# A change to a kernel

A Trainium2 kernel in Tile. Each change is traced through the code before it is run; then its result is given, and at the end why.

## The inputs

From the reference program:

~~~python
D_MODEL = 1024
BATCH = 1
SEQ = 1024
DEPTH = 2
N_MIXERS = 2
N_MLSTM_LAYERS = (DEPTH + N_MIXERS - 1) // N_MIXERS
N_ATTN_LAYERS = DEPTH // N_MIXERS
MLSTM_HEADS = 4
MLSTM_QK_DIM = D_MODEL // (2 * MLSTM_HEADS)
MLSTM_V_DIM = D_MODEL // MLSTM_HEADS
MLSTM_CHUNK = 128
MLSTM_N_GATES = 4 * MLSTM_HEADS
MLSTM_IN_WIDTH = 2 * MLSTM_HEADS * MLSTM_QK_DIM + 2 * D_MODEL + MLSTM_N_GATES
FGATE_BIAS_LO = 3.0
FGATE_BIAS_HI = 6.0
ATTN_HEAD_DIM = 64
ATTN_Q_HEADS = D_MODEL // ATTN_HEAD_DIM
ATTN_KV_HEADS = 4
ATTN_GROUP = ATTN_Q_HEADS // ATTN_KV_HEADS
WINDOW = 128
ATTN_BLOCK = 128
ATTN_IN_WIDTH = (ATTN_Q_HEADS + 2 * ATTN_KV_HEADS) * ATTN_HEAD_DIM
ROPE_THETA = 10000.0
D_FF = -(-(8 * D_MODEL) // (3 * 256)) * 256
EPS = 1e-6
kernel_name = "bidir_mlstm_swa_hybrid_trunk"
_drawn_inputs = setup_inputs
def setup_inputs(seed: int = 0) -> dict:
    key = jax.random.key(seed)
    ks = jax.random.split(key, 16)
    f32 = jnp.float32
    def w(k, shape, fan_in):
        return jax.random.normal(k, shape, f32) * (fan_in ** -0.5)
    x = jax.random.normal(ks[0], (BATCH, SEQ, D_MODEL), f32)
    positions = jnp.broadcast_to(jnp.arange(SEQ, dtype=jnp.int32), (BATCH, SEQ))
    norm_mix_w = 1.0 + 0.02 * jax.random.normal(ks[1], (DEPTH, D_MODEL), f32)
    norm_ffn_w = 1.0 + 0.02 * jax.random.normal(ks[2], (DEPTH, D_MODEL), f32)
    norm_final_w = 1.0 + 0.02 * jax.random.normal(ks[3], (D_MODEL,), f32)
    mlstm_w_in = w(ks[4], (N_MLSTM_LAYERS, D_MODEL, MLSTM_IN_WIDTH), D_MODEL)
    fbias = jnp.linspace(FGATE_BIAS_LO, FGATE_BIAS_HI, MLSTM_HEADS, dtype=f32)
    base = jnp.stack([jnp.zeros_like(fbias), fbias, jnp.zeros_like(fbias), fbias], axis=0)
    mlstm_b_gate = (base[None] + 0.1 * jax.random.normal(ks[5], (N_MLSTM_LAYERS, 4, MLSTM_HEADS), f32)
                    ).reshape(N_MLSTM_LAYERS, MLSTM_N_GATES)
    mlstm_norm_w = 1.0 + 0.02 * jax.random.normal(ks[6], (N_MLSTM_LAYERS, D_MODEL), f32)
    mlstm_w_out = w(ks[7], (N_MLSTM_LAYERS, D_MODEL, D_MODEL), D_MODEL)
    attn_w_in = w(ks[8], (N_ATTN_LAYERS, D_MODEL, ATTN_IN_WIDTH), D_MODEL)
    attn_sink = 0.5 * jax.random.normal(ks[9], (N_ATTN_LAYERS, ATTN_Q_HEADS), f32)
    attn_w_out = w(ks[10], (N_ATTN_LAYERS, ATTN_Q_HEADS * ATTN_HEAD_DIM, D_MODEL), ATTN_Q_HEADS * ATTN_HEAD_DIM)
    ffn_w_in = w(ks[11], (DEPTH, D_MODEL, 2 * D_FF), D_MODEL)
    ffn_w_out = w(ks[12], (DEPTH, D_FF, D_MODEL), D_FF)
    return {"x": x, "positions": positions, "norm_mix_w": norm_mix_w, "norm_ffn_w": norm_ffn_w,
            "norm_final_w": norm_final_w, "mlstm_w_in": mlstm_w_in, "mlstm_b_gate": mlstm_b_gate,
            "mlstm_norm_w": mlstm_norm_w, "mlstm_w_out": mlstm_w_out, "attn_w_in": attn_w_in,
            "attn_sink": attn_sink, "attn_w_out": attn_w_out, "ffn_w_in": ffn_w_in,
            "ffn_w_out": ffn_w_out}
def setup_inputs(seed=0):
    import zlib
    import numpy as np
    out = dict(_drawn_inputs(seed))
    spreads = {}
    factors = {'norm_ffn_w': 2.905,
     'norm_final_w': 8.987,
     'mlstm_norm_w': 4.691,
     'attn_sink': 64.0,
     'attn_w_in': 2.725,
     'attn_w_out': 2.731}
    for name, (base, spread) in spreads.items():
        noise = np.random.default_rng([zlib.crc32(name.encode()), seed]).standard_normal(out[name].shape)
        drawn = base * np.exp(spread * noise) if base else spread * noise
        out[name] = __import__('jax').numpy.asarray(drawn.astype(out[name].dtype))
    for name, factor in factors.items():
        out[name] = (out[name] * factor).astype(out[name].dtype)
    return out
~~~

## The kernel

This version passes the check below. Parts that the changes do not touch are left out, as marked.

~~~python
import math
from contextlib import ExitStack, contextmanager
from fractions import Fraction
import numpy as np
import concourse.bass as bass
import concourse.tile as tile
from concourse import mybir
from concourse._compat import with_exitstack
from concourse.masks import make_identity
F32 = mybir.dt.float32
F32R = mybir.dt.float32r
I32 = mybir.dt.int32
# ... lines 13 to 16 left out
P = 128
S = 1024
D = 1024
KT = D // P
HALF = 512
NH = 4
DV = 256
VX = DV + 2
NC = 8
DFF = 2816
NF = DFF // P
EPS = 1e-6
NEG = -3.0e38
SLAB = 2 * S
# ... lines 31 to 37 stand in the diff
MAGIC = 12582912.0
TWO_PI = 6.283185307179586
def _pieces(n, bits):
    rest = Fraction("6.28318530717958647692528676655900576839433879875021164194988918461563281257")
    out = []
    for _ in range(n):
        step = Fraction(2) ** (math.floor(math.log2(float(rest))) - bits + 1)
        q = (rest / step).__floor__() * step
# ... lines 46 to 51 stand in the diff
        m()
        while n < len(fill) * (i + 1) // len(main):
            fill[n]()
            n += 1
def three(pairs):
    return [(l[a], r[b]) for a, b in ((0, 0), (0, 1), (1, 0)) for l, r in pairs]
class Pair:
    def __init__(self, tiles):
        self.tiles = tiles
    def __getitem__(self, key):
        rows, cols = key
        a, b = cols.start or 0, cols.stop or SLAB
# ... lines 64 to 66 left out
class Trunk:
    def __init__(self, ctx, tc, h):
# ... lines 69 to 72 left out
        self.sl = pool("sl", N_UNITS)
        dram = ctx.enter_context(tc.tile_pool(name="keep", bufs=1, space=DRAM))
        self.ykeep = [dram.tile([P, SLAB], F32, name=f"ykeep{i}") for i in range(6)]
        self.hkeep = [[[dram.tile([P, S], F32, name=f"hkeep{i}_{p}_{j}") for j in range(4)] for p in range(NP)] for i in range(2)]
        self.gkeep = dram.tile([4, NH, S], F32, name="gkeep")
        self.xkeep = [dram.tile([P, S], F32, name=f"xkeep{d}") for d in range(KT)]
# ... lines 79 to 83 left out
        self.tiles = self.feed(self.sources())
    def nm(self, s):
        self.n += 1
        return f"{s}_{self.n}"
    @contextmanager
    def phase(self, name, n_t2, banks, spare=0):
        tc = self.tc
        with tc.tile_pool(name=name, bufs=2) as tmp:
            with tc.tile_pool(name=name + "p", bufs=2, space=PSUM) as ps:
                self.tmp, self.n_t2, self.ps, self.banks, self.spare = tmp, n_t2, ps, banks, spare
# ... lines 94 to 99 stand in the diff
        return self.tmp.tile(shape, dtype, name=self.nm(tag), tag=tag, bufs=bufs)
    def t2(self, dtype=F32):
        return self.t([P, HALF], dtype, "t2", self.n_t2)
    def bank(self, tag):
        return self.ps.tile([P, HALF], F32, name=self.nm(tag), tag=tag, bufs=self.banks[tag])
    def setup(self):
        nc, c = self.nc, self.const
        self.nw = c.tile([P, 6, KT], F32, name="nw")
# ... lines 108 to 116 left out
    def sources(self):
        h = self.h
        cols = lambda src: [src[:, o:o + D] for o in range(0, src.shape[-1], D)]
        out = [h["m_gate"]]
        for u in range(3 * NH):
            out += cols(h["m_in"][u])
        for u in range(4):
            out += cols(h["m_out"][u])
        ffn = [[], []]
        for i in range(2):
# ... lines 127 to 134 stand in the diff
        for u in range(4):
            att += cols(h["a_out"][u])
        return out + ffn[0] + att + ffn[1]
    def feed(self, srcs):
        def load(i):
# ... lines 140 to 147 stand in the diff
        yield
        for j in range(1, AHEAD):
            load(j)
        for i in range(len(srcs)):
            load(i + AHEAD)
            yield ready.pop(0)
# ... lines 154 to 160 stand in the diff
            nc.scalar.activation(hi[:, c], r[:, c], AF.Copy)
            (nc.vector if fast else nc.gpsimd).tensor_tensor(lo[:, c], r[:, c], hi[:, c].bitcast(F32), op=ALU.subtract)
        return hi, lo
    def w(self, fast=False):
        return self.cut_tiles.pop() if self.cut_tiles else self.cut(fast=fast)
# ... lines 166 to 171 stand in the diff
    def split_scaled(self, hi, lo, src, scale):
        self.nc.scalar.activation(hi, src, AF.Copy, scale=scale)
        self.nc.vector.scalar_tensor_tensor(
            lo, src, scale, hi.bitcast(F32), op0=ALU.mult, op1=ALU.subtract
        )
    def mm3(self, out, pairs, start=True, stop=True):
        jobs = three(pairs)
        for i, (l, r) in enumerate(jobs):
# ... lines 180 to 183 left out
    def product(self, pairs, done, n, rows=P, cols=HALF, bank="mm"):
        st = {}
        def part(i):
            if i == 0:
                p = pairs()
                st["ps"] = self.bank(bank)[:rows, :cols]
# ... lines 190 to 197 left out
    def load_x(self, src):
        self.x = [self.unit(name="x") for _ in range(KT)]
        for half in range(2):
            o = slice(half * HALF, (half + 1) * HALF)
            for d in range(KT):
                self.nc.sync.dma_start(self.x[d][:, o], src[d][:, o])
    def keep_x(self, d):
        self.nc.scalar.dma_start(self.xkeep[d], self.x[d])
# ... lines 206 to 209 left out
    def norm_begin(self, which, kind="plain"):
        self.which = which
        self.seen = [0, 0]
        self.kind = kind
        self.R = self.const.tile([P, S], F32, name=self.nm("R"), tag="R", bufs=1)
        self.rcol = self.const.tile([P, NC], F32, name=self.nm("rcol"), tag="rcol", bufs=1)
        if kind == "plain":
            self.hn = [[None] * KT for _ in range(2)]
        if kind == "forms":
            self.forms = []
# ... lines 220 to 227 left out
    def norm_square(self, d, half):
# ... lines 229 to 235 left out
        sq = self.t2()
        nc.scalar.activation(sq, x, AF.Square)
        eng = nc.vector if n == KT - 1 else nc.gpsimd
        eng.tensor_tensor(acc, acc, sq, op=ALU.add)
    def norm_split_row(self, d):
        for i, name in enumerate(("hnh", "hnl")):
            self.hn[i][d] = self.unit(F32R, name)
        self.split_scaled(self.hn[0][d], self.hn[1][d], self.x[d], self.nw[:, self.which, d:d + 1])
    def norm_square_row(self, d):
        nc = self.nc
        if not self.seen[0]:
            nc.scalar.activation(self.R, self.x[d], AF.Square)
        else:
            sq = self.unit(name="sq")
            nc.scalar.activation(sq, self.x[d], AF.Square)
            nc.vector.tensor_tensor(self.R, self.R, sq, op=ALU.add)
        self.seen = [n + 1 for n in self.seen]
    def norm_direct(self, half):
        nc = self.nc
        V, G = nc.vector, nc.gpsimd
        a, b = (self.slab() for _ in range(2))
        for d in range(KT):
# ... lines 258 to 261 left out
            else:
                G.tensor_tensor(sq, x, x, op=ALU.mult)
        V.tensor_tensor(a[:, :S], a[:, :S], b[:, :S], op=ALU.add)
        G.tensor_tensor(a[:, S:], a[:, S:], b[:, S:], op=ALU.add)
# ... lines 266 to 269 left out
    def norm_add(self, d, half):
        if self.kind == "plain":
            self.norm_split(d, half)
        self.norm_square(d, half)
    def norm_forms(self, i):
        nc = self.nc
        V, A, G = nc.vector, nc.scalar, nc.gpsimd
        xa, xb = self.x[i], self.x[i + 4]
        wa, wb = (self.nw[:, self.which, d:d + 1] for d in (i, i + 4))
        lo_, hi_ = slice(0, HALF), slice(HALF, S)
        f1 = self.unit(F32R, "f1")
        self.split_scaled(f1[:, lo_], f1[:, hi_], xa[:, lo_], wa)
# ... lines 282 to 298 stand in the diff
            "t1": two(f12, lo_), "t2": two(f12, hi_), "t3": two(f34, lo_), "t4": two(f34, hi_),
        })
    def rsqrt(self, out, ss, n, tag, w):
        nc = self.nc
        v = self.t([P, w], F32, tag + "v", 2)
        g = self.t([P, w], F32, tag + "g", 2)
        nc.vector.tensor_scalar(v, ss, 1.0 / n, EPS, op0=ALU.mult, op1=ALU.add)
        nc.gpsimd.tensor_tensor(out, v, self.mhalf[:, :w], op=ALU.pow)
        for _ in range(2):
# ... lines 308 to 310 left out
    def norm_sums(self, half):
        nc = self.nc
        pss = self.bank("mx")
# ... lines 314 to 319 left out
    def spread(self, t, n):
        nc = self.nc
        hi, lo = (self.t2(F32R)[:, :n] for _ in range(2))
        for j in range(n // P):
            o = slice(j * P, (j + 1) * P)
            r = self.rcol[:, t // P + j:t // P + j + 1]
            nc.vector.tensor_scalar(hi[:, o], self.ident, r, None, op0=ALU.mult)
            nc.vector.scalar_tensor_tensor(
                lo[:, o], self.ident, r, hi[:, o].bitcast(F32), op0=ALU.mult, op1=ALU.subtract
            )
        rb = self.bank("mx")[:, :n]
        nc.tensor.matmul(rb, lhsT=self.ones_r, rhs=hi, start=True, stop=False)
        nc.tensor.matmul(rb, lhsT=self.ones_r, rhs=lo, start=False, stop=True)
# ... lines 333 to 336 left out
    def last_add(self, d, t, n, po):
# ... lines 338 to 344 left out
        sq = self.t2()[:, :n]
        nc.scalar.activation(sq, x, AF.Square)
        if d < KT - 1:
# ... lines 348 to 361 left out
    def last_out(self, t, n):
# ... lines 363 to 373 left out
        for k in range(KT):
# ... lines 375 to 379 left out
    def norm_end(self):
        sums = lambda: [self.norm_sums(half) for half in range(2)]
        rows = lambda: [self.norm_rows(half) for half in range(2)]
        self.pending = [sums, rows]
    def settle(self):
        if self.pending:
            self.pending.pop(0)()
    def Rv(self, half):
        return self.R[:, half * HALF:(half + 1) * HALF]
    def dense_pairs(self, w, half, m=P):
        hi, lo = w
        return [((hi[:, k * m:(k + 1) * m], lo[:, k * m:(k + 1) * m]), self.hnv(k, half)) for k in range(KT)]
    def dense(self, w, half, m=P, bank="mm"):
        box = []
        for f in self.product(lambda: self.dense_pairs(w, half, m), box.append, 1, rows=m, bank=bank):
            f()
        return box[0]
    def v_parts(self, done):
        st = {}
        def part(c, j, n, i):
# ... lines 400 to 402 left out
            if j == 0 and i == 0:
                st[c] = self.bank("mm")[:, :DV]
            w = st["w"][j]
            pairs = []
            for k in range(4):
                x, e = self.hnv(4 * j + k, half), k * DV
                pairs.append(((x[0][:, o:o + P], x[1][:, o:o + P]), (w[0][:, e:e + DV], w[1][:, e:e + DV])))
            jobs = three(pairs)
# ... lines 411 to 414 left out
                )
            if j == 1 and i == n - 1:
                done(c, st[c])
        order = [(0, 0), (1, 0), (0, 1), (1, 1)] + [(c, j) for c in range(2, NC) for j in range(2)]
        return [lambda c=c, j=j, i=i: part(c, j, 2, i) for c, j in order for i in range(2)]
    def left(self, m=HALF):
# ... lines 421 to 452 stand in the diff
        for k, f in enumerate(forms):
            c = slice(k * P, (k + 1) * P)
            l, r = out[left], f[right]
            for a, b in ((0, 0), (0, 1), (1, 0)):
                self.nc.tensor.matmul(
# ... lines 458 to 492 stand in the diff
        A, V = self.nc.scalar, self.nc.vector
        seven = lambda *args, **kw: self.seven(cur, forms, *args, **kw)
        roll = list(roll)
        rolled = lambda: roll.pop(0)() if roll else None
        st = {}
        pa = st["a"] = self.bank("mm")
        seven(pa, "a11", "b11")
        p1 = st["p1"] = self.t2()
        A.activation(p1, pa, AF.Copy)
        rolled()
        pe = st["e"] = self.bank("mm")
        seven(pe, "s4", "b22")
        more()
        seven(pa, "a12", "b21", start=False)
        rolled()
        pb = st["b"] = self.bank("mm")
        seven(pb, "s2", "t2")
        self.settle()
        u2 = st["u2"] = self.t2()
        V.tensor_tensor(u2, pb, p1, op=ALU.add)
        pc = st["c"] = self.bank("mm")
        seven(pc, "s1", "t1")
        rolled()
        self.settle()
        taken[0](st)
        more()
        seven(pb, "s3", "t3", start=False)
        u3 = st["u3"] = self.t2()
        V.tensor_tensor(u3, pb, p1, op=ALU.add)
        taken[1](st)
        more()
        pd = st["d"] = self.bank("mm")
        seven(pd, "a22", "t4")
        rolled()
        taken[2](st)
        more()
    def ffn_up(self, i, side=()):
        nc = self.nc
        V, A, G = nc.vector, nc.scalar, nc.gpsimd
# ... lines 532 to 538 stand in the diff
            roll = ()
# ... lines 540 to 549 stand in the diff
                V.tensor_tensor(u2, st["c"], u2, op=ALU.add)
                g0 = st["g0"] = self.t2()
                V.tensor_tensor(g0, st["a"], R0, op=ALU.mult)
                A.activation(g0, g0, AF.Silu)
                G.tensor_tensor(g0, g0, R0, op=ALU.mult)
                V.tensor_tensor(u2, st["e"], u2, op=ALU.add)
                V.tensor_tensor(u2, u2, R1, op=ALU.mult)
                A.activation(u2, u2, AF.Silu)
                G.tensor_tensor(u2, u2, R1, op=ALU.mult)
            def two(st):
                c22 = self.t2()
                V.tensor_tensor(c22, st["c"], st["u3"], op=ALU.add)
                V.tensor_tensor(hs[:, hi_], st["u2"], c22, op=ALU.mult)
            def three_(st):
                u3 = st["u3"]
                V.tensor_tensor(u3, st["d"], u3, op=ALU.add)
                V.tensor_tensor(hs[:, lo_], st["g0"], u3, op=ALU.mult)
            self.strassen(cur, forms, more, roll, (one, two, three_))
# ... lines 568 to 575 stand in the diff
                V.tensor_tensor(t34[:, lo_], hs[:, hi_], ha[:, hi_], op=ALU.subtract)
                V.tensor_tensor(t34[:, hi_], hs[:, lo_], t12[:, hi_], op=ALU.subtract)
                nc.scalar.dma_start(self.hkeep[i][p][3], t34)
            for _ in range(2):
                next(side, None)
            cur = nxt
        self.cur = cur
    def ffn_down(self, i, which, final=False):
# ... lines 584 to 639 stand in the diff
        for j, (t, n) in enumerate(parts):
            for e, d in enumerate(D_ORDER):
                if j == 0:
                    ws.append(self.w())
                    if e + 1 < KT:
                        self.ahead()
                w = ws[e]
                po = self.bank("mm")[:, :n]
                jobs = []
                for k, f in enumerate(hs):
                    c = slice(k * P, (k + 1) * P)
                    jobs += three([((w[0][:, c], w[1][:, c]), tuple(h[:, t:t + n] for h in f))])
                for a, (l, r) in enumerate(jobs):
                    nc.tensor.matmul(po, lhsT=l, rhs=r, start=a == 0, stop=a == len(jobs) - 1)
                self.last_add(d, t, n, po)
                if j and e == 0:
                    self.last_sums(*parts[j - 1])
                if j and e == 2:
                    self.last_out(*parts[j - 1])
        self.last_sums(*parts[-1])
        self.last_out(*parts[-1])
    def out_pair(self, ys, last=False):
        nc = self.nc
        st = {}
        def piece(e, half):
            d = D_ORDER[e]
            def pairs():
                if e % 2 == 0 and half == 0:
                    st["w"] = self.w()
                if e % 2 == 1 and half == 0 and not (last and e == KT - 1):
                    self.ahead()
                w = st["w"]
                c = (e % 2) * HALF
                return [
# ... lines 674 to 677 left out
                    for j, y in enumerate(ys) for k in range(2)
                ]
            def done(po):
                x = self.xv(d, half)
                nc.vector.tensor_tensor(x, x, po, op=ALU.add)
                if last and e % 2 and half:
                    i = e // 2
                    if i == 3:
                        self.first, todo = self.left()
                        for f in todo:
# ... lines 688 to 694 left out
    def take_back(self, kept, y):
        raw = self.slab()
# ... lines 697 to 709 left out
    def gates(self):
        nc, h, c = self.nc, self.h, self.rows_pool
        V, A, T = nc.vector, nc.scalar, nc.tensor
# ... lines 713 to 717 left out
        E = self.t2()[:, :P]
# ... lines 719 to 727 left out
        Q = 64
# ... lines 729 to 741 left out
        I, F, a, e, z, z2, p, b, M, it = (tile_() for _ in range(10))
# ... lines 743 to 747 left out
        V.tensor_scalar(a, e, 2.0, None, op0=ALU.add)
        V.reciprocal(z2, a)
        V.tensor_tensor(z, e, z2, op=ALU.mult)
        V.tensor_tensor(z2, z, z, op=ALU.mult)
# ... lines 752 to 754 left out
        V.scalar_tensor_tensor(p, p, 1.0, z, op0=ALU.add, op1=ALU.mult)
        V.tensor_scalar(F, F, 0.0, None, op0=ALU.min)
# ... lines 757 to 773 left out
        V.tensor_tensor(am, bl, cl, op=ALU.add)
# ... lines 775 to 794 left out
        V.tensor_tensor(ml, mp, cl, op=ALU.max)
        V.tensor_scalar(nml, ml, -1.0, None, op0=ALU.mult)
        V.tensor_scalar(M, cm, mp, None, op0=ALU.max)
# ... lines 798 to 812 left out
        V.tensor_tensor(e, b, M, op=ALU.add)
# ... lines 814 to 829 left out
    def m_in(self, hh, t):
        nc, h = self.nc, self.h
        V, A = nc.vector, nc.scalar
        st = {}
        def feature(unit, w, half):
            dst = lambda: t["qk" if unit == 0 else "so"][:, w * S + half * HALF:w * S + (half + 1) * HALF]
            def pairs():
# ... lines 837 to 866 left out
    def m_mix(self, hh, st, keep):
        nc = self.nc
        V, A, G, T = nc.vector, nc.scalar, nc.gpsimd, nc.tensor
# ... lines 870 to 957 left out
        def step(s, d):
# ... lines 959 to 963 left out
            pairs = [(part(st["s"][s // 4], d, c % 4), vxc(c))]
# ... lines 965 to 1008 left out
        steps = []
# ... lines 1010 to 1018 left out
    def mlstm(self):
        nc, h = self.nc, self.h
        with ExitStack() as es:
            self.rows_pool = es.enter_context(self.tc.tile_pool(name="rows", bufs=1))
            es.enter_context(self.phase("m", 5, dict(mm=2, pn=2, pk=2, mx=2)))
            self.norm_begin(0)
            self.load_x([h["x"][:, d] for d in range(KT)])
            gates = self.gates()
            next(gates)
            with self.tc.manual_schedule(engines={mybir.EngineType.Activation}):
                sums = [self.norm_direct(half) for half in range(2)]
                for half in range(2):
                    for d in range(KT):
# ... lines 1032 to 1037 left out
            st = [{} for _ in range(NH)]
            ins = [self.m_in(hh, st[hh]) for hh in range(NH)]
            mix = [self.m_mix(hh, st[hh], self.ykeep[hh] if hh < NH - 1 else None) for hh in range(NH)]
            marks = (11, 16, 28, 36, 44)
            norms = [lambda: self.norm_sums(0), lambda: self.norm_rows(0), lambda: self.norm_sums(1), lambda: self.norm_rows(1)]
            for i, f in enumerate(ins[0][0]):
                if i in (1, 3, 4, 7):
                    norms.pop(0)()
# ... lines 1046 to 1050 left out
            for hh in range(NH):
                early, steps, late, y = mix[hh]
                if hh + 1 < NH:
                    weave(steps, ins[hh + 1][0])
                    nxt = mix[hh + 1][0]
                    both = [late[0], nxt[0], late[1], late[2], nxt[1], late[3], late[4], nxt[2], nxt[3]]
                    weave(both, ins[hh + 1][1])
                else:
                    backs = [self.take_back(self.ykeep[j], y01[j]) for j in range(2)]
                    self.load_x([h["x"][:, d] for d in range(KT)])
                    back = lambda: self.take_back(self.ykeep[2], y2)()
                    idle = [lambda: None]
                    a, b = 4, 6
                    weave(steps[:a] + backs + steps[a:b])
                    weave(steps[b:] + [back] + late[:1] + 4 * idle + late[1:] + 4 * idle, self.out_pair(y01))
            self.norm_begin(1, "forms")
            weave(self.out_pair([y2, y], True))
            self.norm_end()
    def rope_tables(self):
# ... lines 1070 to 1076 stand in the diff
        invf = self.const.tile([P, 1], F32, name="invf")
        nc.sync.dma_start(invf, self.h["invf"])
        pi = r1.bitcast(I32)
        for j in range(4):
            nc.sync.dma_start(pi[32 * j:32 * j + 32], self.h["pos"][:, j * Q:(j + 1) * Q].broadcast_to([32, Q]))
        V.tensor_copy(kl, pi)
        yield
        V.tensor_scalar(ang, kl, invf, None, op0=ALU.mult)
        yield
        V.tensor_scalar(kh, ang, 1.0 / (TWO_PI * 4096.0), MAGIC, op0=ALU.mult, op1=ALU.add)
        yield
        V.tensor_scalar(kh, kh, -MAGIC, 4096.0, op0=ALU.add, op1=ALU.mult)
        yield
        q = _pieces(9, 7)
        V.scalar_tensor_tensor(r1, kh, -q[0], ang, op0=ALU.mult, op1=ALU.add)
        yield
        for x in q[1:4]:
            V.scalar_tensor_tensor(r1, kh, -x, r1, op0=ALU.mult, op1=ALU.add)
            yield
        V.tensor_scalar(kl, r1, 1.0 / TWO_PI, MAGIC, op0=ALU.mult, op1=ALU.add)
        yield
        V.tensor_scalar(kl, kl, -MAGIC, None, op0=ALU.add)
        yield
        seq = [(kh, q[0]), (kh, q[1])]
        for j in range(7):
            seq += [(kh, q[j + 2]), (kl, q[j])]
        r = ang
# ... lines 1104 to 1107 left out
        V.tensor_scalar(kl, r, lim, -lim, op0=ALU.min, op1=ALU.max)
        yield
        A.activation(kl, kl, AF.Sin)
        put(1, kl)
        yield
        V.tensor_scalar(r1, r, 1.5707963267948966, None, op0=ALU.add)
        yield
        V.tensor_scalar(kh, r1, 3.141592653589793, -TWO_PI, op0=ALU.is_gt, op1=ALU.mult)
        yield
        V.tensor_tensor(r1, r1, kh, op=ALU.add)
        yield
        V.tensor_scalar(r1, r1, lim, -lim, op0=ALU.min, op1=ALU.max)
        yield
        A.activation(r1, r1, AF.Sin)
        put(0, r1)
        yield
    def load_tables(self):
        self.cos, self.sin = self.unit(), self.unit()
        for i, tab in enumerate((self.cos, self.sin)):
            for j in range(4):
                self.nc.sync.dma_start(tab[32 * j:32 * j + 32], self.tkeep[i])
    def rope_in(self, u, scale, pre=None):
        nc = self.nc
        V, G = nc.vector, nc.gpsimd
        st = {"late": []}
# ... lines 1133 to 1138 left out
        def second(half, p2):
# ... lines 1140 to 1147 left out
            for j, src in ((0, a), (1, c)):
                hi, lo = (sp[:, (j + i) * HALF:(j + i + 1) * HALF] for i in (0, 2))
# ... lines 1150 to 1158 left out
        def dense(w, half):
            def pairs():
# ... lines 1161 to 1212 left out
    def attn_soft(self, g, b, st):
        nc = self.nc
        V, A, G, T = nc.vector, nc.scalar, nc.gpsimd, nc.tensor
# ... lines 1216 to 1247 left out
    def attn_tr(self, g, b, st):
        k0, nk = self.band(b)
        def block(t):
# ... lines 1251 to 1253 left out
            hi, lo = self.t2(F32R), self.t2(F32R)
# ... lines 1255 to 1257 left out
    def attn_pv(self, g, b, st):
        nc = self.nc
        V, A, G = nc.vector, nc.scalar, nc.gpsimd
# ... lines 1261 to 1277 left out
        if g < 2:
            keep = self.ykeep[3 + g].rearrange("p (j t) -> p j t", j=2)
# ... lines 1280 to 1286 left out
    def attn_setup(self):
        nc = self.nc
        V, G = nc.vector, nc.gpsimd
# ... lines 1290 to 1303 left out
    def attn(self):
        nc = self.nc
        def tables():
            for half in range(2):
                for tab in (self.cos, self.sin):
                    tb = tab[:, half * HALF:(half + 1) * HALF]
                    (nc.gpsimd if half else nc.vector).tensor_tensor(tb, tb, self.Rv(half), op=ALU.mult)
        with self.phase("a", 6, dict(mm=3, sc=2, tp=2, mx=1)):
# ... lines 1312 to 1320 left out
            st = [{} for _ in units]
# ... lines 1322 to 1326 left out
            for i in range(n + 3):
# ... lines 1328 to 1335 left out
                if i in (NQ - 1, NQ):
                    j = i + 1 - NQ
                    backs.append(self.take_back(self.ykeep[3 + j], y01[j]))
                if i == NQ:
                    for f in backs:
                        f()
                    self.load_x(self.xkeep)
# ... lines 1343 to 1346 left out
                    k = max(0, len(outs) * (i - NQ) // (n + 2 - NQ))
                    fill, no = outs[no:k], k
                weave([lambda m=m: [f() for f in m] for m in main], fill)
            self.norm_begin(3, "forms")
            weave(self.out_pair(self.y23, True))
            self.norm_end()
# ... lines 1353 to 1360 stand in the diff
        self.attn()
        with self.phase("f1", 9, dict(mm=6, mx=2), 3):
            self.ffn_up(1)
            self.ffn_down(1, 4, final=True)
@with_exitstack
def trunk(ctx: ExitStack, tc: tile.TileContext, h):
    Trunk(ctx, tc, h).run()
def _pack(w):
    k, n = w.shape[0] // P, w.shape[1]
    return w.reshape(k, P, n).transpose(1, 0, 2).reshape(P, k * n)
def _two(a, b):
    return np.concatenate([_pack(a), _pack(b)], axis=1)
def _pack_out(wo):
    w = wo.reshape(2, 4, P, KT, P)[:, :, :, list(D_ORDER)].reshape(2, 4, P, 2, 4, P).transpose(0, 3, 2, 4, 1, 5)
    return np.ascontiguousarray(w).reshape(4, P, 2 * D)
def arrange(inp):
    g = lambda n: np.asarray(inp[n])
    out = {}
    out["x"] = np.ascontiguousarray(g("x")[0].T.reshape(KT, P, S).transpose(1, 0, 2))
    out["pos"] = np.ascontiguousarray(g("positions").reshape(1, S))
    j = np.arange(P) % 32
    out["invf"] = (np.float64(10000.0) ** (-j / 32.0)).astype(np.float32).reshape(P, 1)
    col = lambda v: v.reshape(KT, P).T
    nm, nf = g("norm_mix_w"), g("norm_ffn_w")
    out["norms"] = np.ascontiguousarray(np.stack(
        [col(nm[0]), col(nf[0]), col(nm[1]), col(nf[1]), col(g("norm_final_w")), col(g("mlstm_norm_w")[0])],
        axis=1,
    ))
    w = g("mlstm_w_in")[0]
    gw = w[:, 3072:].reshape(D, 4, 4)
    bg = g("mlstm_b_gate")[0].reshape(4, 4)
    kinds = [0, 2, 1, 3]
    out["bgate"] = np.ascontiguousarray(bg[kinds].reshape(16, 1))
    out["m_gate"] = _pack(np.ascontiguousarray(gw[:, kinds].reshape(D, 16)))
    units = []
    for hh in range(NH):
        units.append(_two(w[:, hh * P:(hh + 1) * P], w[:, 512 + hh * P:512 + (hh + 1) * P]))
        o = 2048 + hh * DV
        units.append(_two(w[:, o:o + P], w[:, o + P:o + DV]))
        wv = w[:, 1024 + hh * DV:1024 + (hh + 1) * DV]
        units.append(_two(wv[:512], wv[512:]))
    out["m_in"] = np.stack(units)
    out["m_out"] = _pack_out(g("mlstm_w_out")[0])
    w = g("attn_w_in")[0]
    wq = w[:, :1024].reshape(D, 16, 2, 32)
    wk = w[:, 1024:1280].reshape(D, 4, 2, 32)
    wv = w[:, 1280:]
    ab = lambda t: _two(*(np.ascontiguousarray(t[:, :, i]).reshape(D, P) for i in range(2)))
    qs = [ab(wq[:, 4 * q:4 * q + 4]) for q in range(4)]
    units = [qs[0], ab(wk), _two(wv[:512], wv[512:])] + qs[1:]
    out["a_in"] = np.stack(units)
    out["a_out"] = _pack_out(g("attn_w_out")[0])
    out["sink"] = np.ascontiguousarray(np.broadcast_to(g("attn_sink"), (P, 16)))
    fi, fo = g("ffn_w_in"), g("ffn_w_out")
# ... lines 1415 to 1424 stand in the diff
    from concourse.bass_utils import run_bass_kernel_spmd
    nc = bacc.Bacc("TRN2", target_bir_lowering=False, num_devices=1, dynamic_dma_scratch_size=1024)
    arrays, h = {}, {}
    for name, a in arrange(inputs).items():
        arrays[f"in_{name}_dram"] = a
        h[name] = nc.dram_tensor(
            f"in_{name}_dram", a.shape, mybir.dt.from_np(a.dtype), kind="ExternalInput"
        ).ap()
    h["out"] = nc.dram_tensor("out_0_dram", (P, KT, S), F32, kind="ExternalOutput").ap()
# ... lines 1434 to 1437 left out
    return np.ascontiguousarray(o.transpose(1, 0, 2).reshape(D, S).T).reshape(1, S, D)
~~~

## The check

Each version is built for the chip and then run in the instruction-level simulator with its race detector on. The run must end, and the outputs must be finite and agree with the reference within bounds. A version can fail by a data race, a semaphore race, a deadlock, NaN or inf, wrong values, a read of memory that it has not written, or a refusal by the build. The simulator fills memory that was never written with NaN and refuses most reads of bytes that still belong to an earlier tile. Tile gives a tile its slot at its first write; tiles of one tag take their slots in the order in which the code first writes them, while other ready work may be reordered; a deadlock over slots is found when the kernel is built. The race detector takes semaphore waits and drains, with what follows from them, as order. Queue order serves between TensorE's matmuls and transposes, except in the row-tile case below; on another engine it does not order a compute instruction's write after an earlier compute instruction's read, whatever the distance. It also counts as data races, when nothing orders them, two engines on one PSUM bank and 32-partition quadrant, reads included; two matmuls from different row tiles of one tiling mode into one bank and quadrant; and two Pool instructions in which different Q7 cores both read or both write the same 16 partitions, the cores being counted from each operand's start partition. A wait on an engine's compute instruction covers its earlier compute instructions. Most reads of SBUF or PSUM bytes last written under another tensor's name are refused, padding included.

## Change 1, to the kernel above

~~~diff
--- before.py
+++ after.py
@@ -31,7 +31,14 @@
 UNIT = 1032
 N_UNITS = 46
 NP = NF // 2
-CHUNKS = ((0, 4), (4, 8), (8, 11))
+STEPS = (
+    ((0, (0, 1, 2)), (1, (0, 1, 2, 3)), (2, (0, 1, 2, 3)), (3, (1, 2, 3, 4)),
+     (0, (3, 4, 5, 6)), (1, (4, 5, 6, 7)), (2, (4, 5, 6, 7)), (3, (5, 6, 7, 8)),
+     (0, (7, 8, 9, 10)), (1, (8, 9, 10)), (2, (8, 9, 10)), (3, (9, 10, 0))),
+    ((0, (0, 1, 2, 3)), (1, (0, 1, 2, 3)), (2, (1, 2, 3, 4)), (3, (2, 3, 4, 5)),
+     (0, (4, 5, 6, 7)), (1, (4, 5, 6, 7)), (2, (5, 6, 7, 0)), (3, (6, 7, 0, 1))),
+)
+PLAIN = (8, 9, 10)
 D_ORDER = (0, 4, 1, 5, 2, 6, 3, 7)
 AHEAD = 2
 NQ = 20
@@ -46,6 +53,9 @@
         out.append(float(q))
         rest -= q
     return out
+def down_order(i):
+    out = [(d, pairs) for e, pairs in STEPS[i] for d in (e, e + 4)]
+    return out + [(d, PLAIN) for d in D_ORDER] if i else out
 def weave(main, fill=()):
     n = 0
     for i, m in enumerate(main):
@@ -94,6 +104,8 @@
                 yield
     def unit(self, dtype=F32, name="slab"):
         return self.sl.tile([P, UNIT], dtype, name=self.nm(name), tag="unit")[:, :S]
+    def wide(self, tag):
+        return self.t([P, S], F32, "s", self.spare)
     def slab(self, dtype=F32, name="slab"):
         return Pair([self.unit(dtype, name) for _ in range(2)])
     def t(self, shape, dtype, tag, bufs):
@@ -127,8 +139,10 @@
             for p in range(NP):
                 for f in (p, p + NP):
                     ffn[i] += cols(h["ffn_in"][i, f])
-            for p0, p1 in CHUNKS:
-                ffn[i] += [h["ffn_out"][i, d, :, 2 * p0 * P:2 * p1 * P] for d in D_ORDER]
+            at = 0
+            for d, pairs in down_order(i):
+                ffn[i].append(h["ffn_out"][i, :, at:at + 2 * len(pairs) * P])
+                at += 2 * len(pairs) * P
         att = []
         for u in range(6):
             att += cols(h["a_in"][u])
@@ -140,8 +154,8 @@
             if i >= len(srcs):
                 return
             n = srcs[i].shape[-1]
-            raw = self.unit(name="raw")[:, :n]
-            self.nc.sync.dma_start(raw, srcs[i])
+            raw = self.unit(F32R, "raw")[:, :n]
+            self.nc.sync.dma_start(raw.bitcast(F32), srcs[i])
             ready.append((raw, n))
         ready = []
         load(0)
@@ -154,7 +168,8 @@
     def cut(self, fast=False):
         nc = self.nc
         r, n = next(self.tiles)
-        hi, lo = self.unit(F32R, "wh")[:, :n], self.unit(F32R, "wl")[:, :n]
+        hi, lo = self.unit(F32R, "wh")[:, :n], r
+        r = r.bitcast(F32)
         m = n // 2 if fast else n
         for o in range(0, n, m):
             c = slice(o, o + m)
@@ -166,6 +181,8 @@
     def ahead(self):
         if not self.cut_tiles:
             self.cut_tiles.append(self.cut())
+    def split_here(self, hi, lo):
+        self.split(hi, lo, lo.bitcast(F32))
     def split(self, hi, lo, src, eng=None):
         self.nc.scalar.activation(hi, src, AF.Copy)
         (eng or self.nc.vector).tensor_tensor(lo, src, hi.bitcast(F32), op=ALU.subtract)
@@ -282,17 +299,16 @@
         pair = lambda n: (self.unit(F32R, n + "h"), self.unit(F32R, n + "l"))
         f23 = pair("f23")
         self.split_scaled(*f23, xb, wb)
-        f12 = pair("f12")
         ya = self.unit(name="ya")
         A.activation(ya, xa, AF.Copy, scale=wa)
-        t12, t34 = self.unit(name="t12"), self.unit(name="t34")
+        f12, f34 = pair("f12"), pair("f34")
+        t12, t34 = (f[1].bitcast(F32) for f in (f12, f34))
         V.tensor_tensor(t12[:, lo_], ya[:, hi_], ya[:, lo_], op=ALU.subtract)
         V.scalar_tensor_tensor(t12[:, hi_], xb[:, hi_], wb, t12[:, lo_], op0=ALU.mult, op1=ALU.subtract)
         V.scalar_tensor_tensor(t34[:, lo_], xb[:, hi_], wb, ya[:, hi_], op0=ALU.mult, op1=ALU.subtract)
         V.scalar_tensor_tensor(t34[:, hi_], xb[:, lo_], wb, t12[:, hi_], op0=ALU.mult, op1=ALU.subtract)
-        self.split(*f12, t12)
-        f34 = pair("f34")
-        self.split(*f34, t34)
+        self.split_here(*f12)
+        self.split_here(*f34)
         two = lambda f, c: (f[0][:, c], f[1][:, c])
         self.forms.append({
             "b11": (f1[:, lo_], f1[:, hi_]), "b21": two(f23, lo_), "b22": two(f23, hi_),
@@ -421,32 +437,30 @@
         V = self.nc.vector
         g, u = next(self.tiles)[0], next(self.tiles)[0]
         lo_, hi_ = slice(0, m), slice(m, 2 * m)
-        a11, a12, a21, a22 = g[:, lo_], g[:, hi_], u[:, lo_], u[:, hi_]
-        wide = (lambda: self.t([P, S], F32, "s", self.spare)) if self.spare else (lambda: self.unit(name="s"))
-        s12, s34 = wide(), wide()
-        pair = lambda n: tuple(self.unit(F32R, n + x)[:, :2 * m] for x in "hl")
+        a11, a12, a21, a22 = (t.bitcast(F32)[:, c] for t in (g, u) for c in (lo_, hi_))
+        unit = lambda n: self.unit(F32R, n)[:, :2 * m]
         two = lambda f, c: (f[0][:, c], f[1][:, c])
-        out = {}
+        out, st = {}, {}
         def one():
-            wa = pair("wa")
-            self.split(*wa, g)
+            s12, s34 = st["s"] = unit("s12"), unit("s34")
+            V.tensor_tensor(s12.bitcast(F32)[:, lo_], a21, a22, op=ALU.add)
+            V.tensor_tensor(s12.bitcast(F32)[:, hi_], s12.bitcast(F32)[:, lo_], a11, op=ALU.subtract)
+            V.tensor_tensor(s34.bitcast(F32)[:, lo_], a11, a21, op=ALU.subtract)
+            V.tensor_tensor(s34.bitcast(F32)[:, hi_], a12, s12.bitcast(F32)[:, hi_], op=ALU.subtract)
+            wa = unit("wa"), g
+            self.split_here(*wa)
             out["a11"], out["a12"] = two(wa, lo_), two(wa, hi_)
-            V.tensor_tensor(s12[:, lo_], a21, a22, op=ALU.add)
-            V.tensor_tensor(s12[:, hi_], s12[:, lo_], a11, op=ALU.subtract)
         def two_():
-            V.tensor_tensor(s34[:, lo_], a11, a21, op=ALU.subtract)
-            V.tensor_tensor(s34[:, hi_], a12, s12[:, hi_], op=ALU.subtract)
-            wc = pair("wc")
-            self.split(*wc, s34[:, :2 * m])
+            wc = unit("wc"), st["s"][1]
+            self.split_here(*wc)
             out["s3"], out["s4"] = two(wc, lo_), two(wc, hi_)
         def three_():
-            wb = pair("wb")
-            self.split(*wb, s12[:, :2 * m])
+            wb = unit("wb"), st["s"][0]
+            self.split_here(*wb)
             out["s1"], out["s2"] = two(wb, lo_), two(wb, hi_)
         def four():
-            wd = self.unit(F32R, "wd")
-            out["a22"] = (wd[:, :m], wd[:, m:2 * m])
-            self.split(*out["a22"], a22)
+            out["a22"] = (u[:, lo_], u[:, hi_])
+            self.split_here(*out["a22"])
         return out, [one, two_, three_, four]
     def seven(self, out, forms, ps, left, right, start=True, stop=True):
         last = len(forms) - 1
@@ -458,35 +472,33 @@
                     ps, lhsT=l[a][:, c], rhs=r[b], start=start and k + a + b == 0,
                     stop=stop and k == last and a == 1, skip_group_check=True,
                 )
-    def hidden_forms(self, i, p0, p1):
+    def hidden_forms(self, i, pairs):
         lo_, hi_ = slice(0, HALF), slice(HALF, S)
-        forms = [{} for _ in range(p0, p1)]
-        def load(p, j, cols):
-            raw = self.unit(name="hraw")[:, cols]
-            self.nc.sync.dma_start(raw, self.hkeep[i][p][j][:, cols])
-            return raw
+        forms = {p: {} for p in pairs}
+        def load(t, p, j, cols):
+            self.nc.sync.dma_start(t.bitcast(F32), self.hkeep[i][p][j][:, cols])
         def single(p):
-            raw = load(p, 0, lo_)
             f = self.unit(F32R, "f1")
-            forms[p - p0]["b11"] = f[:, lo_], f[:, hi_]
-            self.split(f[:, lo_], f[:, hi_], raw)
+            forms[p]["b11"] = f[:, lo_], f[:, hi_]
+            load(f[:, hi_], p, 0, lo_)
+            self.split_here(f[:, lo_], f[:, hi_])
         def double(p, j, a, b):
-            raw = load(p, j, slice(0, S))
             f = self.unit(F32R, "fh"), self.unit(F32R, "fl")
-            self.split(*f, raw)
-            forms[p - p0][a] = f[0][:, lo_], f[1][:, lo_]
-            forms[p - p0][b] = f[0][:, hi_], f[1][:, hi_]
+            load(f[1], p, j, slice(0, S))
+            self.split_here(*f)
+            forms[p][a] = f[0][:, lo_], f[1][:, lo_]
+            forms[p][b] = f[0][:, hi_], f[1][:, hi_]
         def group(f, *args):
-            return lambda: [f(p, *args) for p in range(p0, p1)]
+            return lambda: [f(p, *args) for p in pairs]
         return forms, [group(single), group(double, 1, "b21", "b22"), group(double, 2, "t1", "t2"), group(double, 3, "t3", "t4")]
-    def hidden_plain(self, i, p0, p1):
+    def hidden_plain(self, i, pairs):
         self.hs = {}
         def get(p, j):
-            raw = self.unit(name="hraw")
-            self.nc.sync.dma_start(raw, self.hkeep[i][p][j])
-            self.hs[p, j] = self.unit(F32R, "hh"), self.unit(F32R, "hl")
-            self.split(*self.hs[p, j], raw)
-        todo = [(p, j) for j in range(2) for p in range(p0, p1)]
+            h = self.unit(F32R, "hh"), self.unit(F32R, "hl")
+            self.nc.sync.dma_start(h[1].bitcast(F32), self.hkeep[i][p][j])
+            self.split_here(*h)
+            self.hs[p, j] = h
+        todo = [(p, j) for j in range(2) for p in pairs]
         n = -(-len(todo) // 4)
         return [lambda a=a: [get(*t) for t in todo[a:a + n]] for a in range(0, 4 * n, n)]
     def strassen(self, cur, forms, more, roll, taken):
@@ -532,7 +544,6 @@
         side = iter(side)
         cur, self.first = self.first, None
         lo_, hi_ = slice(0, HALF), slice(HALF, S)
-        plain = CHUNKS[-1][0] if i else NP
         forms = self.forms
         for n in range(NF):
             p, second = n // 2, n % 2
@@ -540,10 +551,11 @@
             if n + 1 < NF:
                 nxt, todo = self.left()
             else:
-                nxt, todo = self.left((CHUNKS[0][1] - CHUNKS[0][0]) * P)
-                self.dforms, roll = self.hidden_forms(i, *CHUNKS[0])
+                pairs = STEPS[i][0][1]
+                nxt, todo = self.left(len(pairs) * P)
+                self.dforms, roll = self.hidden_forms(i, pairs)
             more = lambda: todo.pop(0)() if todo else None
-            hs = self.unit(name="hs")
+            hs = self.wide("hs")
             R0, R1 = self.Rv(0), self.Rv(1)
             def one(st):
                 u2 = st["u2"]
@@ -568,8 +580,8 @@
             nc.scalar.dma_start(self.hkeep[i][p][second], hs)
             if not second:
                 ha = hs
-            elif p < plain:
-                t12, t34 = self.unit(name="t12"), self.unit(name="t34")
+            elif not i or p not in PLAIN:
+                t12, t34 = self.wide("t12"), self.wide("t34")
                 V.tensor_tensor(t12[:, lo_], ha[:, hi_], ha[:, lo_], op=ALU.subtract)
                 V.tensor_tensor(t12[:, hi_], hs[:, hi_], t12[:, lo_], op=ALU.subtract)
                 nc.scalar.dma_start(self.hkeep[i][p][2], t12)
@@ -584,56 +596,60 @@
         nc = self.nc
         V, G = nc.vector, nc.gpsimd
         lo_, hi_ = slice(0, HALF), slice(HALF, S)
-        cur, forms = self.cur, self.dforms
-        for ci, (p0, p1) in enumerate(CHUNKS):
-            last = ci == len(CHUNKS) - 1
-            if last:
-                self.norm_begin(which, "final" if final else "plain")
-                if final:
-                    self.down_plain(p0, p1)
-                    return
+        cur, live = self.cur, self.dforms
+        steps = STEPS[i]
+        for n, (e, pairs) in enumerate(steps):
+            last = n + 4 >= len(steps) and not final
+            end = n + 1 == len(steps)
+            if last and self.x is None:
+                self.norm_begin(which)
                 self.x = [None] * KT
-            for e in range(4):
-                nxt, todo, roll = None, [], ()
-                if e < 3:
-                    nxt, todo = self.left((p1 - p0) * P)
-                elif not last:
-                    q0, q1 = CHUNKS[ci + 1]
-                    if final and ci + 2 == len(CHUNKS):
-                        roll = self.hidden_plain(i, q0, q1)
-                    else:
-                        nxt, todo = self.left((q1 - q0) * P)
-                        nforms, roll = self.hidden_forms(i, q0, q1)
-                more = lambda: todo.pop(0)() if todo else None
-                xa, xb = self.unit(name="x"), self.unit(name="x")
-                for x, d in ((xa, e), (xb, e + 4)):
-                    nc.sync.dma_start(x, self.xkeep[d])
-                def one(st):
-                    V.tensor_tensor(xa[:, lo_], xa[:, lo_], st["a"], op=ALU.add)
-                    V.tensor_tensor(xa[:, hi_], xa[:, hi_], st["c"], op=ALU.add)
-                    V.tensor_tensor(xa[:, hi_], xa[:, hi_], st["e"], op=ALU.add)
-                    G.tensor_tensor(xa[:, hi_], xa[:, hi_], st["u2"], op=ALU.add)
-                def two(st):
-                    V.tensor_tensor(xb[:, hi_], xb[:, hi_], st["c"], op=ALU.add)
-                    G.tensor_tensor(xb[:, hi_], xb[:, hi_], st["u3"], op=ALU.add)
-                def three_(st):
-                    u3 = st["u3"]
-                    V.tensor_tensor(u3, st["d"], u3, op=ALU.add)
-                    V.tensor_tensor(xb[:, lo_], xb[:, lo_], u3, op=ALU.add)
-                self.strassen(cur, forms, more, roll, (one, two, three_))
-                for x, d in ((xa, e), (xb, e + 4)):
-                    nc.scalar.dma_start(self.xkeep[d], x)
-                    if last:
-                        self.x[d] = x
-                        self.norm_split_row(d)
-                        self.norm_square_row(d)
-                cur = nxt
-            if not last:
-                forms = nforms if nxt else None
-        self.norm_end()
-    def down_plain(self, p0, p1):
-        nc = self.nc
-        hs = [self.hs[p, j] for j in range(2) for p in range(p0, p1)]
+            nxt, todo, roll = None, [], ()
+            if not end:
+                after = steps[n + 1][1]
+                nxt, todo = self.left(len(after) * P)
+                new, roll = self.hidden_forms(i, [p for p in after if p not in pairs])
+            elif final:
+                new, roll = {}, self.hidden_plain(i, PLAIN)
+            more = lambda: todo.pop(0)() if todo else None
+            xa, xb = self.wide("x"), self.wide("x")
+            for x, d in ((xa, e), (xb, e + 4)):
+                nc.sync.dma_start(x, self.xkeep[d])
+            E = V if end else G
+            def keep(x, d):
+                nc.scalar.dma_start(self.xkeep[d], x)
+                if last:
+                    self.x[d] = x
+                    self.norm_split_row(d)
+                    self.norm_square_row(d)
+            def one(st):
+                V.tensor_tensor(xa[:, lo_], xa[:, lo_], st["a"], op=ALU.add)
+                V.tensor_tensor(xa[:, hi_], xa[:, hi_], st["c"], op=ALU.add)
+                V.tensor_tensor(xa[:, hi_], xa[:, hi_], st["e"], op=ALU.add)
+                E.tensor_tensor(xa[:, hi_], xa[:, hi_], st["u2"], op=ALU.add)
+                keep(xa, e)
+            def two(st):
+                V.tensor_tensor(xb[:, hi_], xb[:, hi_], st["c"], op=ALU.add)
+                E.tensor_tensor(xb[:, hi_], xb[:, hi_], st["u3"], op=ALU.add)
+            def three_(st):
+                u3 = st["u3"]
+                V.tensor_tensor(u3, st["d"], u3, op=ALU.add)
+                V.tensor_tensor(xb[:, lo_], xb[:, lo_], u3, op=ALU.add)
+                if end and not final:
+                    self.ahead()
+                keep(xb, e + 4)
+            self.strassen(cur, [live[p] for p in pairs], more, roll, (one, two, three_))
+            cur = nxt
+            live = {p: f for p, f in live.items() if not end and p in after}
+            live.update(new if not end else {})
+        if final:
+            self.norm_begin(which, "final")
+            self.down_plain(PLAIN)
+        else:
+            self.norm_end()
+    def down_plain(self, pairs):
+        nc = self.nc
+        hs = [self.hs[p, j] for j in range(2) for p in pairs]
         self.load_x(self.xkeep)
         ws = []
         parts = ((0, HALF), (HALF, 256), (HALF + 256, 256))
@@ -1070,7 +1086,8 @@
         nc = self.nc
         V, A = nc.vector, nc.scalar
         Q = S // 4
-        ang, kh, r1, kl = (self.t([P, Q], F32, f"tab{i}", 1) for i in range(4))
+        tab = self.unit(name="tab")
+        ang, kh, r1, kl = (tab[:, i * Q:(i + 1) * Q] for i in range(4))
         def put(i, tab):
             for j in range(4):
                 nc.sync.dma_start(self.tkeep[i][:, j * Q:(j + 1) * Q], tab[32 * j:32 * j + 32])
@@ -1353,8 +1370,9 @@
     def run(self):
         self.setup()
         self.mlstm()
-        with self.phase("f0", 9, dict(mm=6, mx=2), 2):
+        with self.phase("f0", 9, dict(mm=6, mx=2), 3):
             self.attn_setup()
+            self.x = None
             self.ffn_up(0, self.rope_tables())
             self.ffn_down(0, 2)
             self.load_tables()
@@ -1415,10 +1433,11 @@
     out["ffn_in"] = np.ascontiguousarray(
         fi.reshape(2, KT, P, 2, NF, P).transpose(0, 4, 2, 3, 1, 5)
     ).reshape(2, NF, P, 2 * D)
-    order = [f + o for p0, p1 in CHUNKS for o in (0, NP) for f in range(p0, p1)]
-    out["ffn_out"] = np.ascontiguousarray(
-        fo.reshape(2, NF, P, KT, P)[:, order].transpose(0, 3, 2, 1, 4)
-    ).reshape(2, KT, P, NF * P)
+    fo = fo.reshape(2, NF, P, KT, P)
+    out["ffn_out"] = np.stack([
+        np.concatenate([fo[i, p + o, :, d] for d, pairs in down_order(i) for o in (0, NP) for p in pairs], axis=1)
+        for i in range(2)
+    ])
     return out
 def kernel(**inputs):
     import concourse.bacc as bacc
~~~

### Trace

1. Hunks, in order.
- `CHUNKS` becomes `STEPS` (12 steps for layer 0, 8 for layer 1) plus `PLAIN`; `down_order` lists the (d, pairs) weight tiles.
- `wide` takes a [128, 1024] F32 tile from `self.tmp`, tag `"s"`, `bufs=self.spare`.
- `sources` slices the flat `ffn_out` by a running offset `at`.
- `feed`: `raw` is an F32R unit, filled through `bitcast(F32)`. `cut`: `lo` is `r` itself.
- `split_here` splits in place. `norm_forms`: `t12`, `t34` alias `f12[1]`, `f34[1]`.
- `left`: `s12`, `s34` move from tag `"s"` to tag `"unit"`; the splits write into `g`, `u`, `s12`, `s34`.
- `hidden_forms`, `hidden_plain`: DMA straight into the low tile, keyed by pair.
- `ffn_up`: `hs`, `t12`, `t34` move from tag `"unit"` (46 slots) to tag `"s"`.
- `ffn_down`: loop over `STEPS`; `xa`, `xb` on tag `"s"`; `keep` moves into the callbacks.
- `rope_tables`: four [128, 256] tiles become quarters of one unit.
- `run`: phase `f0` spare goes from 2 to 3; `self.x = None`. Phase `f1` stays at 3.
- `arrange`: `ffn_out` is concatenated in `down_order`. No PSUM tag or bank count changes.

2. Tag `"s"` in `ffn_up`, first trip. `wide` ignores its argument: `self.t([P, S], F32, "s", self.spare)`. So `hs`, `t12`, `t34` share 3 slots in `f0`. At n=0 (p=0, second=0), `hs` is first written in `two`: `V.tensor_tensor(hs[:, hi_], st["u2"], c22, op=ALU.mult)`. It takes one slot, A. After its store to `hkeep`, `ha = hs` keeps it for the next trip. One of three slots is held.

3. Tag `"s"`, second trip. At n=1 (p=0, second=1) the new `hs` takes slot B. With i=0, `not i` is true, so the branch runs. `V.tensor_tensor(t12[:, lo_], ha[:, hi_], ha[:, lo_], ...)` is the first write of `t12`, which takes slot C. All three are held. Can any slot come free before the first write of `t34`? That write is `V.tensor_tensor(t34[:, lo_], hs[:, hi_], ha[:, hi_], op=ALU.subtract)`.
- Slot A (`ha`) is an input of this very instruction.
- Slot B (`hs`) is its other input.
- Slot C (`t12`) is still read by `V.tensor_tensor(t34[:, hi_], hs[:, lo_], t12[:, hi_], ...)`, which itself writes `t34` and so needs the slot of `t34`.
A tile is released only after all of its accessors. Each of the three occupants has an accessor that writes `t34`, and `t34` has no slot. Four tiles must be live at once on three slots. No reordering of other work breaks this, since the cycle lies in the data flow. It is a slot deadlock on every schedule, found at build.

4. Why the constant 3 served before: in the passing code tag `"s"` held only `s12` and `s34`, two at a time, and the four tiles of step 3 came from the 46 units. Phase `f1` also has 3, so p=0 of layer 1 (0 is not in `PLAIN`) would meet the same cycle. Only p=8..10 of layer 1 skip the branch.

5. Is there a refusal for space first? In `f0` tag `"s"` grows by one slot, 4096 bytes per partition, and the tags `tab0..3` vanish, 4 × 1024 = 4096 bytes. The net is zero. `f1` has the same 9 `t2` and 3 `"s"` slots as before. The unit pool stays at 46 × 4128 = 189888 bytes. The footprint does not rise.

6. F32R tiles filled by DMA. The Trainium skill, "DMA: Bandwidth & Descriptors", states that a float32r destination always casts and that casts need the GpSimd queue. The lines `dma_start(raw.bitcast(F32), srcs[i])`, `t.bitcast(F32)` and `h[1].bitcast(F32)` give F32 on both sides, so the Sync queue is legal. Each low tile is then rewritten with an F32R output by the subtract before a matmul reads it. Whether the builder objects to an earlier F32 write into an F32R matmul operand, the Trainium skill does not say; that remains a possible refusal only.

7. In-place splits. In `cut`, ACT writes `hi[:, c]` from `r[:, c]`; the subtract reads `hi`, so it follows the ACT read, and overwrites `r[:, c]` element for element with identical input and output ranges. In `left.one`, the four subtractions read `a11`, `a12`, `a21`, `a22` before `split_here(*wa)` rewrites `g`; these are accesses to one tile, for which Tile places the waits. In `four`, ACT writes `u[:, lo_]` (old `a21`, last read in `one`) from `u[:, hi_]`, and the subtract replaces `u[:, hi_]`. The values equal the old `wd` halves. With m=384, `g` is 768 wide and `unit(n)[:, :2 * m]` matches it.

8. `norm_forms`. Both halves of `t12` and `t34` are written; `t34[:, hi_]` reads `t12[:, hi_]` before `split_here(*f12)` overwrites it. The data order holds. In `single`, the DMA fills `f[:, hi_]` from `hkeep[..][0][:, lo_]`, 512 columns each side, and ACT writes `f[:, lo_]`, so both halves have a writer under the name `f1`.

9. Coverage of `STEPS`. Layer 0: e=0 gets 0-2, 3-6, 7-10; e=1 and e=2 get 0-3, 4-7, 8-10; e=3 gets 1-4, 5-8, then 9, 10, 0. Layer 1: e=0, 1 get 0-7; e=2 gets 1-4 and 5, 6, 7, 0; e=3 gets 2-5 and 6, 7, 0, 1; `PLAIN` adds 8-10. Both layers total 8 × 22 × 128 = 22528 columns, so `np.stack` agrees. `live`: step 0 starts with {0,1,2}, loads 3; step 3 to 4 keeps {3,4}, loads 5, 6; step 10 to 11 keeps {9,10}, reloads 0. An empty `new` yields empty groups. `rolled` and `more` each fire four times. Column order in `arrange` (o outer, p inner) matches `c = slice(k * P, ...)` over `pairs`.

10. Tag `"s"` in `ffn_down`. Each step holds `xa` and `xb`, two of three slots; the readers `keep`, `norm_split_row` and `norm_square_row` write only `xkeep`, units and `R`. The next `xb` waits for `xa`, which frees itself. For layer 0, `last` is true at n=8..11, the final visit of each e, and `self.x = None` makes `norm_begin` run once. No cycle arises here. The body of `norm_begin` has no branch of its own for `"final"`.

11. `rope_tables`. The quarters of `tab` are disjoint, 256 columns each, and each is written before it is read: `r1` by the four DMAs, `kl`, `ang`, `kh` by VectorE. One extra unit is held while the generator runs; the peak unit count cannot be formed from the printed lines.

12. Weighing. The cycle of step 3 is certain and appears at the second trip of `ffn_up(0)`, while the kernel is scheduled at build, so no simulation result comes ahead of it. A refusal over F32R provenance (step 6) is only possible and rests on unstated builder behaviour. Space, indices and in-place order close. The forecast is a build-time slot deadlock on tag `"s"` at the first write of `t34`.

Verdict before the run: it deadlocks (chance of passing: 3 in 100).

### Result

The version deadlocked.

~~~text
DeadlockException: Deadlock detected!
Tile s_919_5488 (needed by I-5492, InstTensorTensor from kernel.py::588) is waiting for a slot of tag 's' of pool 'f0' (bufs=3); all of that tag's slots are held by s_871_5160, s_902_5359, s_918_5487.
Tile t2_968_5840 (needed by I-5841, InstTensorTensor from kernel.py::524) is waiting for a slot of tag 't2' of pool 'f0' (bufs=9); all of that tag's slots are held by t2_930_5564, t2_932_5580, t2_934_5603, t2_935_5605, t2_948_5698, t2_950_5714, t2_952_5737, t2_953_5739, t2_962_5791.
Tile raw_996_6049 (needed by I-6050, InstDMACopy from kernel.py::158) is waiting for a slot of tag 'unit' of pool 'sl' (bufs=46); all of that tag's slots are held by f12h_811_4831, f12h_826_4919, f12h_842_5009, f12h_863_5115, f12l_812_4832, f12l_827_4920, f12l_843_5010, f12l_864_5116, f1_807_4822, f1_822_4910, f1_838_5000, f1_859_5106, f23h_808_4825, f23h_823_4913, f23h_839_5003, f23h_860_5109, f23l_809_4826, f23l_824_4914, f23l_840_5004, f23l_861_5110, f34h_813_4833, f34h_828_4921, f34h_844_5011, f34h_865_5117, f34l_814_4834, f34l_829_4922, f34l_845_5012, f34l_866_5118, raw_938_5631, raw_939_ [cut]
Tile mm_981_5927 (needed by I-5928, InstMatmult from kernel.py::471) is waiting for a slot of tag 'mm' of pool 'f0p' (bufs=6); all of that tag's slots are held by mm_961_5778, mm_963_5793, mm_967_5827, mm_969_5842, mm_975_5887, mm_979_5912.
If the tiles on a line above must be live at the same time, raise bufs= for their tag or give some of them another tag.
  line 1453, in kernel: with tile.TileContext(nc) as tc:
~~~

## Why change 1 failed

Another version passed the same check. Against the failing version (the hunks that bear on the fault; 5 others are left out):

~~~diff
--- before.py
+++ after.py
@@ -105,7 +105,7 @@
     def unit(self, dtype=F32, name="slab"):
         return self.sl.tile([P, UNIT], dtype, name=self.nm(name), tag="unit")[:, :S]
     def wide(self, tag):
-        return self.t([P, S], F32, "s", self.spare)
+        return self.unit(name=tag)
     def slab(self, dtype=F32, name="slab"):
         return Pair([self.unit(dtype, name) for _ in range(2)])
     def t(self, shape, dtype, tag, bufs):
@@ -475,29 +475,31 @@
     def hidden_forms(self, i, pairs):
         lo_, hi_ = slice(0, HALF), slice(HALF, S)
         forms = {p: {} for p in pairs}
-        def load(t, p, j, cols):
-            self.nc.sync.dma_start(t.bitcast(F32), self.hkeep[i][p][j][:, cols])
+        def load(p, j, cols):
+            raw = self.unit(name="hraw")[:, cols]
+            self.nc.sync.dma_start(raw, self.hkeep[i][p][j][:, cols])
+            return raw
         def single(p):
+            raw = load(p, 0, lo_)
             f = self.unit(F32R, "f1")
             forms[p]["b11"] = f[:, lo_], f[:, hi_]
-            load(f[:, hi_], p, 0, lo_)
-            self.split_here(f[:, lo_], f[:, hi_])
+            self.split(f[:, lo_], f[:, hi_], raw)
         def double(p, j, a, b):
+            raw = load(p, j, slice(0, S))
             f = self.unit(F32R, "fh"), self.unit(F32R, "fl")
-            load(f[1], p, j, slice(0, S))
-            self.split_here(*f)
+            self.split(*f, raw)
             forms[p][a] = f[0][:, lo_], f[1][:, lo_]
             forms[p][b] = f[0][:, hi_], f[1][:, hi_]
         def group(f, *args):
             return lambda: [f(p, *args) for p in pairs]
-        return forms, [group(single), group(double, 1, "b21", "b22"), group(double, 2, "t1", "t2"), group(double, 3, "t3", "t4")]
+        return forms, [group(single), group(double, 1, "b21", "b22"), group(double, 2, "t1", "t2"), group(double, 3, "t4", "t3")]
     def hidden_plain(self, i, pairs):
         self.hs = {}
         def get(p, j):
-            h = self.unit(F32R, "hh"), self.unit(F32R, "hl")
-            self.nc.sync.dma_start(h[1].bitcast(F32), self.hkeep[i][p][j])
-            self.split_here(*h)
-            self.hs[p, j] = h
+            raw = self.unit(name="hraw")
+            self.nc.sync.dma_start(raw, self.hkeep[i][p][j])
+            self.hs[p, j] = self.unit(F32R, "hh"), self.unit(F32R, "hl")
+            self.split(*self.hs[p, j], raw)
         todo = [(p, j) for j in range(2) for p in pairs]
         n = -(-len(todo) // 4)
         return [lambda a=a: [get(*t) for t in todo[a:a + n]] for a in range(0, 4 * n, n)]
@@ -581,13 +583,13 @@
             if not second:
                 ha = hs
             elif not i or p not in PLAIN:
-                t12, t34 = self.wide("t12"), self.wide("t34")
+                t12 = self.wide("t12")
                 V.tensor_tensor(t12[:, lo_], ha[:, hi_], ha[:, lo_], op=ALU.subtract)
                 V.tensor_tensor(t12[:, hi_], hs[:, hi_], t12[:, lo_], op=ALU.subtract)
                 nc.scalar.dma_start(self.hkeep[i][p][2], t12)
-                V.tensor_tensor(t34[:, lo_], hs[:, hi_], ha[:, hi_], op=ALU.subtract)
-                V.tensor_tensor(t34[:, hi_], hs[:, lo_], t12[:, hi_], op=ALU.subtract)
-                nc.scalar.dma_start(self.hkeep[i][p][3], t34)
+                V.tensor_tensor(ha[:, hi_], hs[:, hi_], ha[:, hi_], op=ALU.subtract)
+                V.tensor_tensor(ha[:, lo_], hs[:, lo_], t12[:, hi_], op=ALU.subtract)
+                nc.scalar.dma_start(self.hkeep[i][p][3], ha)
             for _ in range(2):
                 next(side, None)
             cur = nxt
~~~

The rule comes from the code and the message: a tile takes its slot at its first write and keeps it until its last accessor ends.

`wide` returns `self.t([P, S], F32, "s", self.spare)`, so `hs`, `t12` and `t34` share the 3 slots of tag `s` in `f0`. At n=1, `ha` (the `hs` of n=0), `hs` and `t12` hold all three. The first write of `t34`, `V.tensor_tensor(t34[:, lo_], hs[:, hi_], ha[:, hi_], ...)`, reads two of them. `t12` is still to be read by the write of `t34[:, hi_]`. Four tiles must be live on three slots.

The message agrees: s_919_5488 waits on s_871_5160, s_902_5359 and s_918_5487. The waiting instruction comes from line 588, which by the hunk numbering is the write of `t34[:, lo_]`, so s_919_5488 is `t34`. The three holders, in order of creation, are `ha`, `hs` and `t12`, the last named just before `t34`. The `t2`, `unit` and `mm` lines are likely work queued behind that wait. In the passing kernel the same subtractions were safe because these tiles came from the 46 `unit` slots.

The repair cures the cycle. `wide` returns `self.unit(name=tag)`, and `t34` is dropped: its halves are written into `ha`, swapped, so three tiles are live. The labels `"t4", "t3"` in `hidden_forms` match the swap. Either edit alone: not run.

On a chip. The build stops while the instructions are being ordered, so no program exists and nothing reaches a chip.

The trace in hindsight. Step 3 decided it: `ha`, `hs` and `t12` each have a reader that writes `t34`. One step is false. Step 7 says "the four subtractions"; they are one add, `a21, a22, op=ALU.add`, and three subtractions, and the order argument stands. Step 4 is loose: the constant 3 served before only in `f1`, while `f0` had 2. The counts of steps 5 and 9 recount correctly: 4096, 189888, 22528. The result settles that no refusal for space or F32R came before the deadlock. Steps 6 to 8, on F32R tiles written as F32 and split in place, describe the failing version, which never ran. The repair undoes the in-place loads of `hidden_forms` and `hidden_plain`, and the five hunks left out hide whether it keeps the rest. Step 10, with `xa` and `xb` on tag `s`, was not run either. It assumed no later reader of `self.x` in left-out lines. Step 11 left the unit peak open.

To carry over. When tiles move to a tag with few slots, count at each first write the tiles of that tag that still have a reader which writes the new tile, including a tile carried over from the previous trip such as `ha`. If that count equals `bufs`, the build deadlocks.
